# A change to a kernel

A Trainium2 kernel in raw Bass. Each change is traced through the code before it is run; then its result is given, and at the end why.

## The inputs

From the reference program:

~~~python
D_MODEL = 1024
BATCH = 1
SEQ = 1024
DEPTH = 1
MIX_WIDTH = D_MODEL
DA_HEADS = 4
DA_QK_DIM = 64
DA_V_DIM = 2 * DA_QK_DIM
DA_WIDTH = DA_HEADS * DA_V_DIM
Q_BLOCK = 128
ML_HEADS = 4
ML_QK_DIM = 64
ML_V_DIM = 128
ML_WIDTH = ML_HEADS * ML_V_DIM
ML_CONV = 4
ML_CHUNK = 64
FORGET_BIAS_LO = 3.0
FORGET_BIAS_HI = 6.0
REL_BUCKETS = 32
REL_MAX_DIST = 128
N_EXPERTS = 32
TOP_K = 4
D_FF = D_MODEL
SWIGLU_LIMIT = 7.0
SWIGLU_ALPHA = 1.702
MOE_BLOCK = 128
NORM_EPS = 1e-5
DA_Q_COLS = DA_HEADS * 2 * DA_QK_DIM
DA_K_COLS = DA_HEADS * 2 * DA_QK_DIM
DA_V_COLS = DA_WIDTH
ML_Q_COLS = ML_HEADS * ML_QK_DIM
ML_K_COLS = ML_HEADS * ML_QK_DIM
ML_V_COLS = ML_WIDTH
ML_O_COLS = ML_WIDTH
ML_GATE_COLS = 2 * ML_HEADS
IN_COLS = DA_Q_COLS + DA_K_COLS + DA_V_COLS + ML_Q_COLS + ML_K_COLS + ML_V_COLS + ML_O_COLS + ML_GATE_COLS
kernel_name = "hymba_diffattn_mlstm_moe_block"
_drawn_inputs = setup_inputs
def setup_inputs(seed: int = 0) -> dict:
    key = jax.random.key(seed)
    ks = jax.random.split(key, 24)
    def nrm(k, shape, s):
        return s * jax.random.normal(k, shape, jnp.float32)
    forget_b = jnp.linspace(FORGET_BIAS_LO, FORGET_BIAS_HI, ML_HEADS, dtype=jnp.float32)[None] + nrm(ks[10], (DEPTH, ML_HEADS), 0.1)
    input_b = nrm(ks[11], (DEPTH, ML_HEADS), 0.1)
    return {
        "x": jax.random.normal(ks[0], (BATCH, SEQ, D_MODEL), jnp.float32),
        "norm_attn_g": 1.0 + nrm(ks[1], (DEPTH, D_MODEL), 0.02),
        "w_in": nrm(ks[2], (DEPTH, D_MODEL, IN_COLS), D_MODEL ** -0.5),
        "rel_bias_table": nrm(ks[3], (REL_BUCKETS, DA_HEADS), 0.5),
        "lambda_q1": nrm(ks[4], (DEPTH, DA_QK_DIM), 0.1),
        "lambda_k1": nrm(ks[5], (DEPTH, DA_QK_DIM), 0.1),
        "lambda_q2": nrm(ks[6], (DEPTH, DA_QK_DIM), 0.1),
        "lambda_k2": nrm(ks[7], (DEPTH, DA_QK_DIM), 0.1),
        "diff_norm_g": 1.0 + nrm(ks[8], (DEPTH, DA_WIDTH), 0.02),
        "mlstm_conv_w": nrm(ks[9], (DEPTH, ML_CONV, ML_Q_COLS + ML_K_COLS), 0.5),
        "mlstm_conv_b": nrm(ks[12], (DEPTH, ML_Q_COLS + ML_K_COLS), 0.02),
        "mlstm_gate_b": jnp.concatenate([input_b, forget_b], axis=-1),
        "mlstm_o_b": nrm(ks[13], (DEPTH, ML_WIDTH), 0.1),
        "mlstm_norm_g": 1.0 + nrm(ks[14], (DEPTH, ML_WIDTH), 0.02),
        "w_out": nrm(ks[15], (DEPTH, MIX_WIDTH, D_MODEL), MIX_WIDTH ** -0.5),
        "norm_ffn_g": 1.0 + nrm(ks[16], (DEPTH, D_MODEL), 0.02),
        "router_w": nrm(ks[17], (DEPTH, D_MODEL, N_EXPERTS), D_MODEL ** -0.5),
        "router_b": nrm(ks[18], (DEPTH, N_EXPERTS), 0.01),
        "expert_w_gu": nrm(ks[19], (DEPTH, N_EXPERTS, D_MODEL, 2 * D_FF), D_MODEL ** -0.5),
        "expert_b_gu": nrm(ks[20], (DEPTH, N_EXPERTS, 2 * D_FF), 0.01),
        "expert_w_down": nrm(ks[21], (DEPTH, N_EXPERTS, D_FF, D_MODEL), D_FF ** -0.5),
        "expert_b_down": nrm(ks[22], (DEPTH, N_EXPERTS, D_MODEL), 0.01),
        "final_norm_g": 1.0 + nrm(ks[23], (D_MODEL,), 0.02),
    }
def setup_inputs(seed=0):
    import zlib
    import numpy as np
    out = dict(_drawn_inputs(seed))
    spreads = {}
    factors = {'expert_b_gu': 8.0, 'expert_b_down': 8.0, 'final_norm_g': 2.91}
    for name, (base, spread) in spreads.items():
        noise = np.random.default_rng([zlib.crc32(name.encode()), seed]).standard_normal(out[name].shape)
        drawn = base * np.exp(spread * noise) if base else spread * noise
        out[name] = __import__('jax').numpy.asarray(drawn.astype(out[name].dtype))
    for name, factor in factors.items():
        out[name] = (out[name] * factor).astype(out[name].dtype)
    return out
~~~

## The kernel

This version passes the check below. Parts that the changes do not touch are left out, as marked.

~~~python
import math
from contextlib import ExitStack
import numpy as np
import concourse.bass as bass
from concourse import mybir
F32 = mybir.dt.float32
I32 = mybir.dt.int32
U32 = mybir.dt.uint32
ALU = mybir.AluOpType
ACT = mybir.ActivationFunctionType
AX = mybir.AxisListType.X
P = 128
SEQ = 1024
D = 1024
NT = SEQ // P
KD = D // P
HALF = 512
DAH, DQ, DV = 4, 64, 128
MLH = 4
IN_COLS = 3080
EPS = 1e-5
REL_BUCKETS, REL_MAX_DIST = 32, 128
STRIP = SEQ + P - 1
MASKED = -1e30
N_EXP, TOP_K, D_FF = 32, 4, 1024
NF = D_FF // P
LIMIT, ALPHA = 7.0, 1.702
ITEM = 256
LISTS = SEQ // P
MAX_EXTRA = 15
ITEMS = N_EXP + MAX_EXTRA
ROUNDS = SEQ // ITEM - 1
WIDTHS = list(range(64, ITEM + 1, 16))
NO_ROW = 1 << 20
V_GA, V_GF, V_GD, V_GM, V_CW, V_CB, V_OB, V_ROWS = 0, 8, 16, 20, 24, 40, 44, 48
LAM_INIT = 0.8 - 0.6 * math.exp(-0.3 * 0)
def bucket_rows():
    rel = np.arange(SEQ - 1, -1, -1)
    exact = REL_BUCKETS // 2
    large = exact + (np.log(np.maximum(rel, 1).astype(np.float32) / exact) / math.log(REL_MAX_DIST / exact)
                     * (REL_BUCKETS - exact)).astype(np.int32)
    bucket = np.where(rel < exact, rel, np.minimum(large, REL_BUCKETS - 1))
    return (np.arange(REL_BUCKETS)[:, None] == bucket[None, :]).astype(np.float32)
class Steps:
    def __init__(self, eng, sem):
        self.eng, self.sem, self.n, self.base = eng, sem, 0, 0
    def do(self, ins):
        self.n += 1
        ins.then_inc(self.sem, 1)
        self.eng.wait_ge(self.sem, self.base + self.n)
def build(nc, x, norm_attn_g, w_in, rel_bias_table, lambda_q1, lambda_k1, lambda_q2, lambda_k2,
# ... lines 52 to 60 left out
    strip_dram = nc.dram_tensor("strip_dram", [DAH, STRIP + 1], F32).ap()
    h2_dram = nc.dram_tensor("h2_dram", [SEQ, D], F32).ap()
    y_dram = nc.dram_tensor("y_dram", [SEQ * TOP_K, D], F32).ap()
    list_dram = nc.dram_tensor("list_dram", [P * N_EXP * LISTS, 1], I32).ap()
    with ExitStack() as ctx:
        def sb(name, shape, dt=F32):
            return ctx.enter_context(nc.sbuf_tensor(name, shape, dt))
        def sem(name):
            return ctx.enter_context(nc.semaphore(name))
        PS = ctx.enter_context(nc.psum_tensor("PS", [P, 8, HALF], F32))
        def bank(b):
            return PS[:, b, :]
        def banks2(b):
            return PS[:, b:b + 2, :].rearrange("p b n -> p (b n)")
        unit = [sb(f"unit{i}", [P, 4128 if i == 0 else 4096]) for i in range(6)]
        pairA, pairB = sb("pairA", [P, 8192]), sb("pairB", [P, 8192])
        unit10, unit11 = sb("unit10", [P, 4096]), sb("unit11", [P, 4096])
        scratch = sb("scratch", [P, 1024])
        def kn(t, k=KD):
            return t.rearrange("p (k n) -> p k n", k=k)
        group_w = [kn(unit[i][:, 0:4096]) for i in (2, 3, 0, 1, 4, 5)]
        x_raw = kn(pairB[:, :])
        hT = kn(pairA[:, :])
        one_hot = unit11[0:REL_BUCKETS, 0:SEQ]
        strip_row = unit11[0:DAH, SEQ:SEQ + STRIP + 1]
        gate_w = kn(unit11[:, 3600:3888])
        vec_rows = unit11[0:V_ROWS, 3888:4016]
        ml_raw = kn(unit10[:, :], 4)
        ml_qk = kn(unit[2][:, :], 4)
        ml_sig = kn(unit[3][:, :], 4)
        da_q = kn(unit11[:, :], DAH)
        da_k = kn(pairB[:, 0:4096], DAH)
        da_v = kn(pairB[:, 4096:8192])
        gate_rows = pairB[:, 4096:5120]
        row_a, row_b, row_c = (pairB[0:MLH, 5120 + 1024 * i:6144 + 1024 * i] for i in range(3))
        row_g = pairB[0:MLH, 4096:5120]
        ml_v = unit[0][:, 0:NT * MLH * (DV + 1)].rearrange("p (t h d) -> p t h d", t=NT, h=MLH)
        o_gate = kn(unit[1][:, :], 4)
        m_wide = kn(unit[3][:, :], MLH)
        ml_decay = kn(unit10[:, 0:1024], 2)
        ml_w = kn(unit10[:, 1024:2048], 2)
        ml_e = kn(unit10[:, 2048:2304], 2)
        ml_h = unit10[:, 2304:2820].rearrange("p (h d) -> p h d", h=MLH)
        ml_hr = kn(unit10[:, 2820:3332], MLH)
        ml_sq = kn(unit10[:, 3332:3844], MLH)
        above = unit10[:, 3844:3972]
        pick = kn(scratch[:, 0:512], 4)
        lam_in = kn(scratch[:, 512:768], 4)
        flip = scratch[:, 768:768 + P]
        strip = kn(unit[4][:, :], DAH)
        prob = [[u[:, 0:1024], u[:, 1024:2048]] for u in (unit[3], unit10)]
        probT = kn(unit[3][:, 2048:3072], 2)
        da_o = kn(unit10[:, 2048:2560], DAH)
        da_sq = kn(unit10[:, 2560:3072], DAH)
        mixT = kn(pairA[:, :])
        w_o = [kn(unit[5][:, :], 4), kn(unit[2][:, :], 4)]
        x1 = kn(pairB[:, :])
        h2 = kn(unit10[:, 0:2048], 2)
        h2T = [kn(unit10[:, 2048 + 1024 * i:3072 + 1024 * i]) for i in range(2)]
        x_again = kn(unit11[:, 0:2048], 2)
        b_gu_rows = unit11[0:N_EXP, 2048:4096]
        chosen = scratch[:, :].rearrange("p (t c e) -> p t c e", t=NT, c=TOP_K)
        b_down = pairA[0:N_EXP, 6144:7168]
        g_allT = kn(pairA[0:N_EXP, 7168:8192])
        n_flags = ROUNDS * N_EXP
        flag, pos, pos2, val_e, val_c, val_n = (unit10[0:1, n_flags * i:n_flags * (i + 1)] for i in range(6))
        eq = kn(unit10[0:1, 1024:1024 + MAX_EXTRA * n_flags], MAX_EXTRA)
        pick_v = kn(unit10[0:1, 2560:2560 + MAX_EXTRA * n_flags], MAX_EXTRA)
        order = kn(unit11[0:1, 2048:2048 + MAX_EXTRA * n_flags], MAX_EXTRA)
        got = unit11[0:1, 3584:3584 + 64]
# ... lines 131 to 133 left out
        y_rows = kn(pairA[:, 6144:8192], 2)
        gu_w = [unit[i][:, 0:4096].rearrange("p (h k f) -> p h k f", h=2, k=KD) for i in range(4)]
        down_w = [kn(unit[4 + c // 2][:, 2048 * (c % 2):2048 * (c % 2) + 2048]) for c in range(4)]
        yT = kn(unit10[:, 2048:4096])
        glu_t = kn(unit10[:, 0:512], 2)
        glu_s = kn(unit10[:, 512:1024], 2)
        lin_b = kn(unit10[:, 1024:1536], 2)
        lin_c = kn(unit10[:, 1536:2048], 2)
        y_in = [unit[i][:, 0:4096].rearrange("p (c d) -> p c d", c=TOP_K) for i in range(4)]
        gain_wide = unit11[:, 0:1024]
        out_sb = kn(unit11[:, 1024:4096], 3)
        ident, ones, before = sb("ident", [P, P]), sb("ones", [P, P]), sb("before", [P, P])
        vec = sb("vec", [P, V_ROWS])
        gd_scaled = sb("gd_scaled", [P, DAH])
        gate_bias = sb("gate_bias", [64, 1])
        neg_half = sb("neg_half", [P, NT])
        ssq, rstd = sb("ssq", [P, NT]), sb("rstd", [P, NT])
        table = sb("table", [REL_BUCKETS, DAH])
        lam = sb("lam", [P, 4])
        a_col, em_col = sb("a_col", [P, NT, MLH]), sb("em_col", [P, NT, MLH])
# ... lines 154 to 216 left out
        def wide(ap, n):
            return ap.unsqueeze(len(ap.shape)).broadcast_to(list(ap.shape) + [n])
        def again(ap, n):
            return ap.unsqueeze(1).broadcast_to([ap.shape[0], n, ap.shape[1]])
        QKM, Q, K, V, MV, MO, GATE = range(7)
# ... lines 222 to 226 left out
        N_OUTS = len(outs)
# ... lines 228 to 230 left out
        ml_tile_end = [max(u for u, (t, _, _) in enumerate(ml_units) if t == n) + 1 for n in range(NT)]
        da_units = [(t, h) for t in range(NT) for h in range(DAH)]
        da_groups = []
        for t, h in da_units:
            da_groups.append([list(range(j, min(j + 4, t + 1))) for j in range(0, t + 1, 4)])
        N_SMALL = 7 + 2 + 1 + 1 + 4 + 1 + 1 + 2
        block = ctx.enter_context(nc.Block())
        @block.sync
        def _(sp):
# ... lines 240 to 252 left out
            sp.dma_start(w_o[0], w_out_k[:, 0:4, :]).then_inc(w_out_in0, 16)
            sp.wait_ge(ml_h_done, len(ml_units))
            sp.dma_start(w_o[1], w_out_k[:, 4:8, :]).then_inc(w_out_in1, 16)
            def load_gu(c, e):
                for h in range(2):
                    sp.dma_start(gu_w[c][:, h], w_gu[e, h, :, :, 256 * c:256 * c + 256]).then_inc(gu_in[c], 16)
            def load_down(c, e):
                sp.dma_start(down_w[c], w_down[e, :, :, 256 * c:256 * c + 256]).then_inc(down_in[c], 16)
# ... lines 261 to 282 left out
            def item_weights(i, e):
                for c in range(4):
                    sp.wait_ge(gu_done, 8 * (i - 1) + 2 * c + 2)
                    load_gu(c, e)
                for c in range(4):
                    sp.wait_ge(yT_ps, 8 * (i - 1) + 2 * c + 3)
                    load_down(c, e)
# ... lines 290 to 309 left out
            for i in range(3):
                sp.wait_ge(out_sent[i], 16 * len(range(i, NT, 3)))
        @block.gpsimd
        def _(pool):
# ... lines 314 to 367 left out
            for t in range(NT):
                for c in range(TOP_K):
                    pool.indirect_dma_start(
                        out=list_dram, out_offset=bass.IndirectOffsetOnAxis(ap=where[:, t, c:c + 1], axis=0),
                        in_=row_id[:, t, c:c + 1], in_offset=None).then_inc(list_out, 16)
            last_x, last_y = pool.to_reg(SEQ - 1), pool.to_reg(SEQ * TOP_K - 1)
            def gather(i):
                for b in range(2):
                    pool.indirect_dma_start(
                        out=xg[:, b, :], out_offset=None, in_=h2_dram,
                        in_offset=bass.IndirectOffsetOnAxis(ap=cur_x[:, b:b + 1], axis=0),
                        bounds_check=last_x, oob_is_err=False).then_inc(xg_in, 16)
# ... lines 380 to 406 left out
        def _(pe):
# ... lines 408 to 413 left out
            def turn_x(t):
                pe.wait_ge(x_scaled, t + 1)
                if t >= 2:
                    pe.wait_ge(hT_ready, t - 1)
                for k in range(KD):
                    ins = pe.transpose(bank(4 + 2 * (t % 2) + k // 4)[:, P * (k % 4):P * (k % 4) + P],
                                       x_raw[:, t, P * k:P * k + P], ident[:, :])
                ins.then_inc(x_turned, 1)
            def project(o):
# ... lines 423 to 433 left out
                for k in range(KD):
                    if kind in (V, MV):
                        ps, lhs, rhs = bank(o % 4), hT[:, k, P * b:P * b + P], group_w[kind][:, k, :]
                    elif kind == GATE:
                        ps, lhs, rhs = bank(o % 4)[0:36, :], gate_w[:, k, :], hT[:, k, HALF * a:HALF * a + HALF]
                    else:
                        ps, lhs = bank(o % 4), group_w[kind][:, k, P * b:P * b + P]
                        rhs = hT[:, k, HALF * a:HALF * a + HALF]
# ... lines 442 to 451 left out
            pe.wait_ge(em_ready, 1)
            for n, row in enumerate((row_c, row_b)):
                for t in range(NT):
                    ins = pe.transpose(bank(4)[:, 32 * n + 4 * t:32 * n + 4 * t + 4], row[:, P * t:P * t + P],
# ... lines 456 to 472 left out
            def ml_scores(u):
                t, h, js = ml_units[u]
                pe.wait_ge(ml_w_ready, u - 1) if u >= 2 else None
                lo = 64 * (h % 2)
                for n, j in enumerate(js):
                    ins = pe.matmul(bank(u % 2)[:, P * n:P * n + P], ml_qk[lo:lo + 64, 2 + h // 2, P * j:P * j + P],
                                    ml_qk[lo:lo + 64, h // 2, P * t:P * t + P], start=True, stop=True)
                ins.then_inc(ml_s_done, 1)
            def ml_sums(u):
                t, h, js = ml_units[u]
                pe.wait_ge(ml_w_ready, u + 1)
                if h == 0 and js[0] == 0 and t >= 2:
                    pe.wait_ge(ml_h_read, t - 1)
                for n, j in enumerate(js):
                    c = (DV + 1) * (h % 2)
                    ins = pe.matmul(bank(2 + 2 * (t % 2) + h // 2)[:, c:c + DV + 1], ml_w[:, u % 2, P * n:P * n + P],
                                    ml_v[:, j, h, :], start=(j == 0), stop=(j == t))
                ins.then_inc(ml_h_done, 1)
            def ml_turn(t):
                pe.wait_ge(ml_norm_ready, t + 1)
                pe.wait_ge(ml_mixed, t) if t else None
                for h in range(MLH):
                    ins = pe.transpose(bank(7)[:, P * h:P * h + P], ml_hr[:, h, :], ident[:, :])
                ins.then_inc(ml_turned, 1)
            pe.wait_ge(qk_done, 4)
            pe.wait_ge(proj_evac, N_OUTS)
            pe.wait_ge(v_ones, 1)
            ml_scores(0)
            for u in range(len(ml_units)):
                if u + 1 < len(ml_units):
                    ml_scores(u + 1)
                ml_sums(u)
                for t in range(NT - 1):
                    if u == ml_tile_end[t] + 1:
                        ml_turn(t)
            ml_turn(NT - 1)
            turned = [0]
            def da_logit(u):
                t, h = da_units[u]
                for m in range(2):
                    if u:
                        pe.wait_ge(da_max, 2 * u - 1 + m)
                    for c in range(0, t + 1, 4):
                        w = P * min(4, t + 1 - c)
                        ins = pe.matmul(bank(2 * m + c // 4)[:, 0:w], da_q[64 * m:64 * m + 64, h, P * t:P * t + P],
                                        da_k[64 * m:64 * m + 64, h, P * c:P * c + w], start=True, stop=True)
                    ins.then_inc(da_logits, 1)
            def da_values(u):
                t, h = da_units[u]
                pe.wait_ge(da_a_ready, u + 1)
                first = turned[0]
                for n, js in enumerate(da_groups[u]):
                    g = first + n
                    if g >= 2:
                        pe.wait_ge(da_aT_ready, g - 1)
                    for i, j in enumerate(js):
                        ins = pe.transpose(bank(4 + g % 2)[:, P * i:P * i + P], prob[u % 2][0][:, P * j:P * j + P],
                                           ident[:, :])
                    ins.then_inc(da_aT_ps, 1)
                if h == 0 and t >= 1:
                    pe.wait_ge(da_o_read, t)
                for n, js in enumerate(da_groups[u]):
                    g = first + n
                    pe.wait_ge(da_aT_ready, g + 1)
                    for i, j in enumerate(js):
                        ins = pe.matmul(bank(6)[:, P * h:P * h + P], probT[:, g % 2, P * i:P * i + P],
                                        da_v[:, j, P * h:P * h + P], start=(j == 0), stop=(j == t))
                ins.then_inc(da_o_done, 1)
                turned[0] += len(da_groups[u])
            def da_turn(t):
                pe.wait_ge(da_norm_ready, t + 1)
                pe.wait_ge(ml_mixed, NT)
                if t:
                    pe.wait_ge(da_mixed, t)
                for h in range(DAH):
                    ins = pe.transpose(bank(7)[:, P * h:P * h + P], da_o[:, h, :], ident[:, :])
                ins.then_inc(da_turned, 1)
            pe.wait_ge(ml_h_read, NT)
            da_logit(0)
            for u in range(len(da_units)):
                if u + 1 < len(da_units):
                    da_logit(u + 1)
                da_values(u)
                if u % DAH == 1 and u > DAH:
                    da_turn(u // DAH - 1)
            da_turn(NT - 1)
            def out_project(t):
                if t == 0:
                    pe.wait_ge(w_out_in0, 16)
                    pe.wait_ge(w_out_in1, 16)
                    pe.wait_ge(da_mixed, NT)
                if t >= 2:
                    pe.wait_ge(x1_ready, t - 1)
                for half in range(2):
                    for k in range(KD):
                        ins = pe.matmul(bank(2 * (t % 2) + half), mixT[:, k, P * t:P * t + P],
                                        w_o[k // 4][:, k % 4, HALF * half:HALF * half + HALF],
                                        start=(k == 0), stop=(k == KD - 1))
                ins.then_inc(out_proj_done, 1)
# ... lines 572 to 597 left out
            for t in range(NT):
                for s in range(t + 1):
                    pe.matmul(bank(7)[:, 32 * t:32 * t + 32], (before if s == t else ones)[:, :], mask[:, s, :],
                              start=(s == 0), stop=(s == t))
            for s in range(NT):
# ... lines 603 to 618 left out
            def turn_rows(i):
                pe.wait_ge(xg_in, 32 * i + 32)
                for q in range(4):
                    for k in range(2):
                        for b in range(2):
                            ins = pe.transpose(bank(2 + q)[:, 256 * k + P * b:256 * k + P * b + P],
                                               xg[:, b, P * (2 * q + k):P * (2 * q + k) + P], ident[:, :])
                    ins.then_inc(xT_ps, 1)
            def by_width(n, widths, body):
                if len(widths) == 1:
                    body(widths[0])
                    return
                mid = len(widths) // 2
                with pe.If(n <= widths[mid - 1]):
                    by_width(n, widths[:mid], body)
                with pe.Else():
                    by_width(n, widths[mid:], body)
# ... lines 636 to 647 left out
                    def gate_up(w):
                        for j in range(NF):
                            if j % 2 == 0:
                                pe.wait_ge(gu_in[j // 2], 32 * i + 32)
                            pe.wait_ge(glu_read, 8 * i + j + 1)
                            for h in range(2):
                                for k in range(KD):
                                    ins = pe.matmul(bank(j % 2)[:, 256 * h:256 * h + w],
                                                    gu_w[j // 2][:, h, k, P * (j % 2):P * (j % 2) + P],
                                                    xT[:, k, 0:w], start=(k == 0), stop=(k == KD - 1))
                            ins.then_inc(gu_done, 1)
# ... lines 659 to 671 left out
                    def item(w):
                        gate_up(w)
                        pe.wait_ge(y_evac, 4 * i + 1)
                        turn_rows(i + 1)
                        down(w)
# ... lines 677 to 686 left out
        def _(act):
# ... lines 688 to 708 left out
            for half in range(2):
                act.activation(strip_row[:, HALF * half:HALF * half + HALF], bank(1 + half)[0:DAH, :],
                               ACT.Copy).then_inc(strip_row_ready, 1)
            for o, (kind, a, b) in enumerate(outs):
                act.wait_ge(proj_done, o + 1)
# ... lines 714 to 716 left out
                if kind == QKM:
                    ins = act.activation(ml_raw[:, b, cols], bank(o % 4), ACT.Copy)
                elif kind == GATE:
                    ins = act.activation(gate_rows[0:36, cols], bank(o % 4)[0:36, :], ACT.Identity,
                                         bias=gate_bias[0:36, :])
                elif kind == Q:
                    if (a, b) == (0, 0):
                        act.wait_ge(strip_out, 16)
                    ins = act.activation(da_q[:, b, cols], bank(o % 4), ACT.Copy, scale=DQ ** -0.5)
                elif kind == K:
                    ins = act.activation(da_k[:, b, cols], bank(o % 4), ACT.Copy)
                elif kind == V:
                    if b == 0:
                        act.wait_ge(cols_ready, 2)
                        act.wait_ge(wide_ready, 8)
                    ins = act.activation(da_v[:, b, :], bank(o % 4), ACT.Copy)
                elif kind == MV:
                    ins = act.activation(ml_v[:, b, :, 0:DV], kn(bank(o % 4), MLH), ACT.Copy)
                else:
                    ins = act.activation(o_gate[:, b, cols], bank(o % 4), ACT.Sigmoid,
                                         bias=vec[:, V_OB + b:V_OB + b + 1])
# ... lines 738 to 747 left out
                if o + 1 == after_group[K]:
# ... lines 749 to 751 left out
                    for n in range(8):
                        act.wait_ge(wide_ps, n + 1)
                        act.activation(m_wide[:, n // 2, HALF * (n % 2):HALF * (n % 2) + HALF], bank(6 + n % 2),
                                       ACT.Copy).then_inc(wide_ready, 1)
            for n in range(8):
                act.wait_ge(strip_flipped, n + 1)
                act.activation(strip[:, n // 2, HALF * (n % 2):HALF * (n % 2) + HALF], bank(6 + n % 2),
                               ACT.Copy).then_inc(strip_ready, 1)
            act.wait_ge(lam_ready, 1)
            act.activation(lam[:, 2:4], lam[:, 0:2], ACT.Exp).then_inc(lam_exp, 1)
            for u, (t, h, js) in enumerate(ml_units):
                if u >= 2:
                    act.wait_ge(ml_w_ready, u - 1)
                for n, j in enumerate(js):
                    if j == t:
                        act.wait_ge(ml_e_ready, MLH * t + h + 1)
                        src, bias = ml_e[:, (MLH * t + h) % 2, :], 0.0
                        ins = act.activation(ml_decay[:, u % 2, P * n:P * n + P], src, ACT.Exp, scale=-1.0)
                    else:
                        ins = act.activation(ml_decay[:, u % 2, P * n:P * n + P], m_wide[:, h, P * t:P * t + P],
                                             ACT.Exp, bias=a_col[:, j, h:h + 1], scale=-1.0)
                ins.then_inc(ml_d_ready, 1)
            def da_exps(u):
                t, h = da_units[u]
                w = P * (t + 1)
                for m in range(2):
                    act.wait_ge(da_max, 2 * u + m + 1)
                    p = prob[u % 2][m][:, 0:w]
                    act.activation(p, p, ACT.Exp, bias=small[:, 8 + 4 * (u % 2) + m:9 + 4 * (u % 2) + m],
                                   accum_out=small[:, 10 + 4 * (u % 2) + m:11 + 4 * (u % 2) + m]).then_inc(da_exp, 1)
            g = 0
            da_exps(0)
            for u in range(len(da_units)):
                if u + 1 < len(da_units):
                    da_exps(u + 1)
                for js in da_groups[u]:
                    act.wait_ge(da_aT_ps, g + 1)
                    w = P * len(js)
                    act.activation(probT[:, g % 2, 0:w], bank(4 + g % 2)[:, 0:w], ACT.Copy).then_inc(da_aT_ready, 1)
                    g += 1
            for t in range(NT):
                act.wait_ge(top_ready, t + 1)
                act.activation(gate[:, t, :], top8[:, 0:TOP_K], ACT.Exp, bias=small[:, 16:17],
                               accum_out=small[:, 17:18]).then_inc(gate_exp, 1)
            act.sem_inc(yT_evac, 2)
            act.sem_inc(y_evac, 1)
            act.sem_inc(lin_read, 2)
            act.sem_inc(y_sent, 1)
            act.wait_ge(items_ready, 1)
            last = act.value_load(n_items[0:1, 0:1], min_val=N_EXP, max_val=ITEMS)
            with act.Fori(0, ITEMS) as i:
                with act.If(i < last):
                    act.wait_ge(cur_b_ready, i + 1)
# ... lines 805 to 813 left out
                    for m in range(KD):
                        act.wait_ge(yT_ps, 8 * i + m + 2)
                        act.activation(yT[:, m, :], bank(6 + m % 2)[:, 0:ITEM], ACT.Copy).then_inc(yT_evac, 1)
                    act.wait_ge(y_sent, i + 1)
                    for q in range(4):
                        act.wait_ge(y_ps, 4 * i + q + 2)
                        act.activation(y_rows[:, q // 2, HALF * (q % 2):HALF * (q % 2) + HALF], bank(2 + q),
                                       ACT.Copy).then_inc(y_evac, 1)
        @block.vector
        def _(dve):
            step = Steps(dve, dve_step)
            junk = unit11[:, 2560:3584]
            def square_sum(t, src):
                step.do(dve.tensor_tensor_reduce(junk, src[:, t, :], src[:, t, :],
                                                 1.0, 0.0, ALU.mult, ALU.add, ssq[:, t:t + 1]))
                dve.tensor_scalar(ssq[:, t:t + 1], ssq[:, t:t + 1], 1.0 / D, EPS, ALU.mult, ALU.add).then_inc(mean_sq, 1)
            dve.wait_ge(x_in[0], 16)
            square_sum(0, x_raw)
            for t in range(NT):
# ... lines 833 to 835 left out
                dve.wait_ge(rstd_ready, t + 1)
                dve.tensor_scalar(x_raw[:, t, :], x_raw[:, t, :], rstd[:, t:t + 1], None, ALU.mult).then_inc(x_scaled, 1)
                if t == 0:
                    dve.wait_ge(vec_ps, 1)
# ... lines 840 to 848 left out
            for n in range(2):
                step.do(dve.tensor_tensor_reduce(lam_in[:, 2 * n, :], lam_in[:, 2 * n, :], lam_in[:, 2 * n + 1, :], 1.0, 0.0,
                                                 ALU.mult, ALU.add, lam[:, n:n + 1]))
            dve.tensor_scalar(gd_scaled[:, :], vec[:, V_GD:V_GD + 4], 1.0 - LAM_INIT, None,
                              ALU.mult).then_inc(lam_ready, 1)
            dve.wait_ge(log_f_part, 1)
            step.do(dve.tensor_scalar(row_b, gate_rows[32:36, :], 0.0, None, ALU.min))
            step.do(dve.tensor_tensor(row_b, row_b, row_a, ALU.subtract))
            def running(src, dst, op):
                s = 1
                while s < SEQ:
                    dve.tensor_tensor(dst[:, s:], src[:, s:], src[:, :SEQ - s], op)
                    step.do(dve.tensor_copy(dst[:, 0:s], src[:, 0:s]))
                    src, dst = dst, src
                    s *= 2
            running(row_b, row_a, ALU.add)
            step.do(dve.tensor_tensor(row_c, row_g, row_b, ALU.subtract))
            step.do(dve.tensor_scalar(row_a, row_c, 0.0, None, ALU.max))
            running(row_a, row_g, ALU.max)
            dve.tensor_tensor(row_b, row_b, row_a, ALU.add).then_inc(em_in, 1)
            dve.wait_ge(proj_evac, after_group[GATE])
            for m in range(4):
                def tap(n):
                    return vec[:, V_CW + 4 * n + m:V_CW + 4 * n + m + 1]
                step.do(dve.tensor_scalar(ml_qk[:, m, :], ml_raw[:, m, :], tap(3), vec[:, V_CB + m:V_CB + m + 1],
                                          ALU.mult, ALU.add))
                for s in range(1, 4):
                    ins = dve.scalar_tensor_tensor(out=ml_qk[:, m, s:], in0=ml_raw[:, m, :SEQ - s], scalar=tap(3 - s),
                                                   in1=ml_qk[:, m, s:], op0=ALU.mult, op1=ALU.add)
                    if s < 3:
                        step.do(ins)
                    else:
                        ins.then_inc(conv_done, 1)
            for m in range(4):
                dve.wait_ge(sig_done, m + 1)
                dve.scalar_tensor_tensor(out=ml_qk[:, m, :], in0=ml_qk[:, m, :], scalar=1.0 if m < 2 else DQ ** -0.5,
                                         in1=ml_sig[:, m, :], op0=ALU.mult, op1=ALU.mult).then_inc(qk_done, 1)
            dve.wait_ge(cols_ps, 1)
            dve.tensor_copy(a_col[:, :, :], kn(bank(4)[:, 0:32])).then_inc(cols_ready, 1)
            dve.tensor_copy(em_col[:, :, :], kn(bank(4)[:, 32:64])).then_inc(cols_ready, 1)
            dve.wait_ge(proj_evac, N_OUTS)
            dve.memset(ml_v[:, :, :, DV:DV + 1], 1.0).then_inc(v_ones, 1)
            step.do(dve.tensor_tensor(o_gate, o_gate, wide(vec[:, V_GM:V_GM + 4], SEQ), ALU.mult))
            dve.wait_ge(lam_exp, 1)
            step.do(dve.tensor_tensor(lam[:, 0:1], lam[:, 3:4], lam[:, 2:3], ALU.subtract))
            step.do(dve.tensor_scalar(lam[:, 1:2], lam[:, 0:1], -LAM_INIT, None, ALU.add))
            def head_mean_square(src, sq):
                step.do(dve.tensor_tensor(sq, src, src, ALU.mult))
                step.do(dve.tensor_reduce(small[:, 0:4], sq, AX, ALU.add))
                dve.tensor_scalar(small[:, 0:4], small[:, 0:4], 1.0 / DV, EPS, ALU.mult, ALU.add).then_inc(mean_sq, 1)
            def ml_finish(t):
                dve.wait_ge(ml_h_done, ml_tile_end[t])
                for b in range(2):
                    ins = dve.tensor_copy(ml_h[:, 2 * b:2 * b + 2, :],
                                          bank(2 + 2 * (t % 2) + b)[:, 0:2 * (DV + 1)].rearrange("p (h d) -> p h d", h=2))
                ins.then_inc(ml_h_read, 1)
                dve.wait_ge(ml_h_read, t + 1)
                step.do(dve.scalar_tensor_tensor(out=small[:, 20:24], in0=ml_h[:, :, DV], scalar=-1.0,
                                                 in1=ml_h[:, :, DV], op0=ALU.mult, op1=ALU.max))
                step.do(dve.tensor_tensor(small[:, 20:24], small[:, 20:24], em_col[:, t, :], ALU.max))
                step.do(dve.reciprocal(small[:, 24:28], small[:, 20:24]))
                dve.wait_ge(ml_turned, t) if t else None
                step.do(dve.tensor_tensor(ml_hr, ml_h[:, :, 0:DV], wide(small[:, 24:28], DV), ALU.mult))
                head_mean_square(ml_hr, ml_sq)
                dve.wait_ge(rstd_ready, NT + t + 1)
                dve.tensor_tensor(ml_hr, ml_hr, wide(small[:, 4:8], DV), ALU.mult).then_inc(ml_norm_ready, 1)
            def ml_mix(t):
                dve.wait_ge(ml_turned, t + 1)
                dve.tensor_tensor(mixT[:, 4:8, P * t:P * t + P], kn(bank(7), 4), o_gate[:, :, P * t:P * t + P],
                                  ALU.mult).then_inc(ml_mixed, 1)
            for u, (t, h, js) in enumerate(ml_units):
                if js[-1] == t:
                    dve.wait_ge(consts, 8)
                    n = MLH * t + h
                    if n >= 2:
                        dve.wait_ge(ml_d_ready, u - 1)
                    dve.scalar_tensor_tensor(out=ml_e[:, n % 2, :], in0=m_wide[:, h, P * t:P * t + P],
                                             scalar=a_col[:, t, h:h + 1], in1=above, op0=ALU.subtract,
                                             op1=ALU.max).then_inc(ml_e_ready, 1)
                dve.wait_ge(ml_s_done, u + 1)
                dve.wait_ge(ml_d_ready, u + 1)
                if u >= 2:
                    dve.wait_ge(ml_h_done, u - 1)
                w = P * len(js)
                dve.tensor_tensor(ml_w[:, u % 2, 0:w], bank(u % 2)[:, 0:w], ml_decay[:, u % 2, 0:w],
                                  ALU.mult).then_inc(ml_w_ready, 1)
                for n in range(NT - 1):
                    if u == ml_tile_end[n]:
                        ml_finish(n)
                    if u == ml_tile_end[n] + 2:
                        ml_mix(n)
            ml_finish(NT - 1)
            ml_mix(NT - 1)
            def da_softmax_in(u):
                t, h = da_units[u]
                w = P * (t + 1)
                s = 8 + 4 * (u % 2)
                if u == 0:
                    dve.wait_ge(strip_ready, 8)
                if u >= 2:
                    dve.wait_ge(da_aT_ps, sum(len(x) for x in da_groups[:u - 1]))
                for m in range(2):
                    dve.wait_ge(da_logits, 2 * u + m + 1)
                    step.do(dve.tensor_tensor_reduce(prob[u % 2][m][:, 0:w], banks2(2 * m)[:, 0:w],
                                                     strip[:, h, SEQ - w:SEQ], 1.0, 3 * MASKED, ALU.add, ALU.max,
                                                     small[:, 28 + m:29 + m]))
                    dve.tensor_scalar(small[:, s + m:s + m + 1], small[:, 28 + m:29 + m], -1.0, None,
                                      ALU.mult).then_inc(da_max, 1)
            def da_combine(u):
                t, h = da_units[u]
                w = P * (t + 1)
                s = 8 + 4 * (u % 2)
                dve.wait_ge(da_exp, 2 * u + 2)
                if u:
                    dve.wait_ge(da_a_ready, u)
                step.do(dve.reciprocal(small[:, 20:22], small[:, s + 2:s + 4]))
                step.do(dve.tensor_tensor(small[:, 22:23], small[:, 21:22], lam[:, 1:2], ALU.mult))
                p0, p1 = prob[u % 2][0][:, 0:w], prob[u % 2][1][:, 0:w]
                step.do(dve.tensor_scalar(p1, p1, small[:, 22:23], None, ALU.mult))
                dve.scalar_tensor_tensor(out=p0, in0=p0, scalar=small[:, 20:21], in1=p1, op0=ALU.mult,
                                         op1=ALU.add).then_inc(da_a_ready, 1)
            def da_finish(t):
                dve.wait_ge(da_o_done, DAH * t + DAH)
                if t:
                    dve.wait_ge(da_turned, t)
                dve.tensor_copy(da_o, kn(bank(6), DAH)).then_inc(da_o_read, 1)
                dve.wait_ge(da_o_read, t + 1)
                head_mean_square(da_o, da_sq)
                dve.wait_ge(rstd_ready, 2 * NT + t + 1)
                dve.tensor_tensor(da_o, da_o, wide(small[:, 4:8], DV), ALU.mult).then_inc(da_norm_ready, 1)
            def da_mix(t):
                dve.wait_ge(da_turned, t + 1)
                dve.tensor_tensor(mixT[:, 0:4, P * t:P * t + P], kn(bank(7), 4), wide(gd_scaled[:, :], P),
                                  ALU.mult).then_inc(da_mixed, 1)
            da_softmax_in(0)
            for u in range(len(da_units)):
                if u + 1 < len(da_units):
                    da_softmax_in(u + 1)
                da_combine(u)
                if u % DAH == 0 and u:
                    da_finish(u // DAH - 1)
                if u % DAH == 2 and u > DAH:
                    da_mix(u // DAH - 1)
            da_finish(NT - 1)
            da_mix(NT - 1)
            def residual(t):
                dve.wait_ge(out_proj_done, t + 1)
                dve.wait_ge(x_again_in[t % 2], 16 * (t // 2 + 1))
                dve.tensor_tensor(x1[:, t, :], banks2(2 * (t % 2)), x_again[:, t % 2, :], ALU.add).then_inc(x1_ready, 1)
                dve.wait_ge(x1_ready, t + 1)
                if t >= 2:
                    dve.wait_ge(h2_out[t % 2], 16 * (t // 2))
                step.do(dve.tensor_tensor_reduce(h2[:, t % 2, :], x1[:, t, :], x1[:, t, :], 1.0, 0.0, ALU.mult, ALU.add,
                                                 ssq[:, t:t + 1]))
                dve.tensor_scalar(ssq[:, t:t + 1], ssq[:, t:t + 1], 1.0 / D, EPS, ALU.mult, ALU.add).then_inc(mean_sq, 1)
                dve.wait_ge(rstd_ready, 3 * NT + t + 1)
                dve.tensor_scalar(h2[:, t % 2, :], x1[:, t, :], rstd[:, t:t + 1], None, ALU.mult).then_inc(h2_ready, 1)
                for kb in range(2):
                    dve.wait_ge(h2_turned, 2 * t + kb + 1)
                    dve.tensor_tensor(h2T[t % 2][:, 4 * kb:4 * kb + 4, :], kn(bank(4 + kb), 4),
                                      wide(vec[:, V_GF + 4 * kb:V_GF + 4 * kb + 4], P), ALU.mult).then_inc(h2T_ready, 1)
            def choose(t):
# ... lines 1011 to 1016 left out
                step.do(dve.tensor_copy(idxf[:, t, :], idx8[:, 0:TOP_K]))
                dve.tensor_scalar(small[:, 16:17], top8[:, 0:1], -1.0, None, ALU.mult).then_inc(top_ready, 1)
                for c in range(TOP_K):
                    ins = dve.tensor_scalar(chosen[:, t, c, :], lanes[:, :], idxf[:, t, c:c + 1], None, ALU.is_equal)
                step.do(ins)
                step.do(dve.tensor_reduce(mask[:, t, :], chosen[:, t, :, :].rearrange("p c e -> p e c"), AX, ALU.add))
                dve.wait_ge(gate_exp, t + 1)
                step.do(dve.reciprocal(small[:, 18:19], small[:, 17:18]))
                step.do(dve.tensor_scalar(gate[:, t, :], gate[:, t, :], small[:, 18:19], None, ALU.mult))
                step.do(dve.tensor_scalar(g_all[:, t, :], chosen[:, t, 0, :], gate[:, t, 0:1], None, ALU.mult))
                for c in range(1, TOP_K):
                    ins = dve.scalar_tensor_tensor(out=g_all[:, t, :], in0=chosen[:, t, c, :], scalar=gate[:, t, c:c + 1],
# ... lines 1029 to 1047 left out
            step.do(dve.tensor_scalar(slot_lo[:, :, :], slot_i[:, :, :], P - 1, 8, ALU.bitwise_and, ALU.logical_shift_left))
            step.do(dve.tensor_scalar(slot_i[:, :, :], slot_i[:, :, :], 7, None, ALU.logical_shift_right))
            step.do(dve.tensor_tensor(slot[:, :, :], slot_i[:, :, :], slot_lo[:, :, :], ALU.add))
            dve.scalar_tensor_tensor(out=where[:, :, :], in0=idxf[:, :, :], scalar=float(LISTS), in1=slot[:, :, :],
# ... lines 1052 to 1055 left out
            for t in range(NT):
                dve.wait_ge(down_bias_done, t + 1)
                dve.tensor_tensor(x1[:, t, :], x1[:, t, :], banks2(2 * (t % 2)), ALU.add).then_inc(x1_full, 1)
            R, N = ROUNDS, ROUNDS * N_EXP
            dve.wait_ge(item_iotas, 3)
# ... lines 1061 to 1077 left out
            for i, (val, tab) in enumerate(((val_e, item_e), (val_c, item_col), (val_n, item_n))):
# ... lines 1079 to 1081 left out
                dve.memset(tab[0:1, ITEMS:ITEMS + 1], 0)
            dve.tensor_scalar(n_items[:, :], src[:, N - 1:N], float(N_EXP), None, ALU.add).then_inc(items_ready, 1)
            dve.wait_ge(list_in, 16)
            step.do(dve.tensor_scalar(x_idx[:, :], y_idx[:, :], 2, None, ALU.logical_shift_right))
# ... lines 1086 to 1092 left out
            def take_xT(i):
                for q in range(4):
                    dve.wait_ge(xT_ps, 4 * i + q + 1)
                    dve.tensor_tensor(xT[:, 2 * q:2 * q + 2, :], kn(bank(2 + q), 2),
                                      wide(vec[:, V_GF + 2 * q:V_GF + 2 * q + 2], ITEM), ALU.mult).then_inc(xT_evac, 1)
# ... lines 1098 to 1148 left out
_INS = ['x', 'norm_attn_g', 'w_in', 'rel_bias_table', 'lambda_q1', 'lambda_k1', 'lambda_q2', 'lambda_k2',
# ... lines 1150 to 1152 left out
def kernel(**inputs):
# ... lines 1154 to 1157 left out
    for name, a in [(n, inputs[n]) for n in _INS] + [("buckets", bucket_rows())]:
        a = np.ascontiguousarray(a)
        arrays[f"in_{name}_dram"] = a
        args.append(nc.dram_tensor(f"in_{name}_dram", a.shape, mybir.dt.from_np(a.dtype), kind="ExternalInput").ap())
    args.append(nc.dram_tensor("out_0_dram", (1, SEQ, D), F32, kind="ExternalOutput").ap())
# ... lines 1163 to 1166 left out
~~~

## The check

Each version is built for the chip and then run in the instruction-level simulator with its race detector on. The run must end, and the outputs must be finite and agree with the reference within bounds. A version can fail by a data race, a semaphore race, a deadlock, NaN or inf, wrong values, a read of memory that it has not written, or a refusal by the build. The simulator fills memory that was never written with NaN and refuses most reads of bytes that still belong to an earlier tile.

## Change 1, to the kernel above

~~~diff
--- before.py
+++ after.py
@@ -109,6 +109,7 @@
         flip = scratch[:, 768:768 + P]
         strip = kn(unit[4][:, :], DAH)
         prob = [[u[:, 0:1024], u[:, 1024:2048]] for u in (unit[3], unit10)]
+        prob.append([u[:, 3072:4096] for u in (unit[3], unit10)])
         probT = kn(unit[3][:, 2048:3072], 2)
         da_o = kn(unit10[:, 2048:2560], DAH)
         da_sq = kn(unit10[:, 2560:3072], DAH)
@@ -505,10 +506,11 @@
                 for t in range(NT - 1):
                     if u == ml_tile_end[t] + 1:
                         ml_turn(t)
-            ml_turn(NT - 1)
             turned = [0]
             def da_logit(u):
                 t, h = da_units[u]
+                if u == 0:
+                    pe.wait_ge(ml_h_read, NT)
                 for m in range(2):
                     if u:
                         pe.wait_ge(da_max, 2 * u - 1 + m)
@@ -526,7 +528,7 @@
                     if g >= 2:
                         pe.wait_ge(da_aT_ready, g - 1)
                     for i, j in enumerate(js):
-                        ins = pe.transpose(bank(4 + g % 2)[:, P * i:P * i + P], prob[u % 2][0][:, P * j:P * j + P],
+                        ins = pe.transpose(bank(4 + g % 2)[:, P * i:P * i + P], prob[u % 3][0][:, P * j:P * j + P],
                                            ident[:, :])
                     ins.then_inc(da_aT_ps, 1)
                 if h == 0 and t >= 1:
@@ -547,14 +549,15 @@
                 for h in range(DAH):
                     ins = pe.transpose(bank(7)[:, P * h:P * h + P], da_o[:, h, :], ident[:, :])
                 ins.then_inc(da_turned, 1)
-            pe.wait_ge(ml_h_read, NT)
             da_logit(0)
-            for u in range(len(da_units)):
-                if u + 1 < len(da_units):
-                    da_logit(u + 1)
-                da_values(u)
-                if u % DAH == 1 and u > DAH:
-                    da_turn(u // DAH - 1)
+            ml_turn(NT - 1)
+            for u in range(1, len(da_units) + 2):
+                if u < len(da_units):
+                    da_logit(u)
+                if u >= 2:
+                    da_values(u - 2)
+                    if u % DAH == 0 and u > DAH:
+                        da_turn(u // DAH - 2)
             da_turn(NT - 1)
             def out_project(t):
                 if t == 0:
@@ -776,15 +779,14 @@
                 w = P * (t + 1)
                 for m in range(2):
                     act.wait_ge(da_max, 2 * u + m + 1)
-                    p = prob[u % 2][m][:, 0:w]
+                    p = prob[u % 3][m][:, 0:w]
                     act.activation(p, p, ACT.Exp, bias=small[:, 8 + 4 * (u % 2) + m:9 + 4 * (u % 2) + m],
                                    accum_out=small[:, 10 + 4 * (u % 2) + m:11 + 4 * (u % 2) + m]).then_inc(da_exp, 1)
             g = 0
-            da_exps(0)
-            for u in range(len(da_units)):
-                if u + 1 < len(da_units):
-                    da_exps(u + 1)
-                for js in da_groups[u]:
+            for u in range(len(da_units) + 2):
+                if u < len(da_units):
+                    da_exps(u)
+                for js in (da_groups[u - 2] if u >= 2 else ()):
                     act.wait_ge(da_aT_ps, g + 1)
                     w = P * len(js)
                     act.activation(probT[:, g % 2, 0:w], bank(4 + g % 2)[:, 0:w], ACT.Copy).then_inc(da_aT_ready, 1)
@@ -938,18 +940,17 @@
                     if u == ml_tile_end[n] + 2:
                         ml_mix(n)
             ml_finish(NT - 1)
-            ml_mix(NT - 1)
             def da_softmax_in(u):
                 t, h = da_units[u]
                 w = P * (t + 1)
                 s = 8 + 4 * (u % 2)
                 if u == 0:
                     dve.wait_ge(strip_ready, 8)
-                if u >= 2:
-                    dve.wait_ge(da_aT_ps, sum(len(x) for x in da_groups[:u - 1]))
+                if u >= 3:
+                    dve.wait_ge(da_aT_ps, sum(len(x) for x in da_groups[:u - 2]))
                 for m in range(2):
                     dve.wait_ge(da_logits, 2 * u + m + 1)
-                    step.do(dve.tensor_tensor_reduce(prob[u % 2][m][:, 0:w], banks2(2 * m)[:, 0:w],
+                    step.do(dve.tensor_tensor_reduce(prob[u % 3][m][:, 0:w], banks2(2 * m)[:, 0:w],
                                                      strip[:, h, SEQ - w:SEQ], 1.0, 3 * MASKED, ALU.add, ALU.max,
                                                      small[:, 28 + m:29 + m]))
                     dve.tensor_scalar(small[:, s + m:s + m + 1], small[:, 28 + m:29 + m], -1.0, None,
@@ -963,7 +964,7 @@
                     dve.wait_ge(da_a_ready, u)
                 step.do(dve.reciprocal(small[:, 20:22], small[:, s + 2:s + 4]))
                 step.do(dve.tensor_tensor(small[:, 22:23], small[:, 21:22], lam[:, 1:2], ALU.mult))
-                p0, p1 = prob[u % 2][0][:, 0:w], prob[u % 2][1][:, 0:w]
+                p0, p1 = prob[u % 3][0][:, 0:w], prob[u % 3][1][:, 0:w]
                 step.do(dve.tensor_scalar(p1, p1, small[:, 22:23], None, ALU.mult))
                 dve.scalar_tensor_tensor(out=p0, in0=p0, scalar=small[:, 20:21], in1=p1, op0=ALU.mult,
                                          op1=ALU.add).then_inc(da_a_ready, 1)
@@ -981,14 +982,16 @@
                 dve.tensor_tensor(mixT[:, 0:4, P * t:P * t + P], kn(bank(7), 4), wide(gd_scaled[:, :], P),
                                   ALU.mult).then_inc(da_mixed, 1)
             da_softmax_in(0)
-            for u in range(len(da_units)):
-                if u + 1 < len(da_units):
-                    da_softmax_in(u + 1)
-                da_combine(u)
-                if u % DAH == 0 and u:
+            ml_mix(NT - 1)
+            for u in range(1, len(da_units) + 1):
+                da_combine(u - 1)
+                if u < len(da_units):
+                    da_softmax_in(u)
+                if u % DAH == 3 and u > DAH:
                     da_finish(u // DAH - 1)
-                if u % DAH == 2 and u > DAH:
-                    da_mix(u // DAH - 1)
+                if u % DAH == 1 and u > 2 * DAH:
+                    da_mix(u // DAH - 2)
+            da_mix(NT - 2)
             da_finish(NT - 1)
             da_mix(NT - 1)
             def residual(t):
~~~

### Trace

1. Hunks in order.
 - `prob.append(...)`: a third probability buffer, `prob[2]` = `unit[3][:, 3072:4096]` and `unit10[:, 3072:4096]`.
 - PE, end of the ML loop: `ml_turn(NT - 1)` leaves its place; `da_logit(0)` takes over the wait on `ml_h_read`.
 - PE `da_values`: transposes read `prob[u % 3][0]`.
 - PE main loop: `da_logit(0)`, `ml_turn(7)`, then u = 1..33 with `da_logit(u)`, `da_values(u - 2)`, and `da_turn(u // 4 - 2)` at u = 8, 12, ..., 32.
 - ACT: `da_exps` uses `u % 3`; probT evacuation lags by two units.
 - DVE: `ml_mix(7)` moves behind `da_softmax_in(0)`; the `da_aT_ps` wait becomes `u >= 3`, `da_groups[:u - 2]`; `prob` uses `u % 3`.
 - DVE main loop: u = 1..32 with `da_combine(u - 1)`, `da_softmax_in(u)`, `da_finish` at u = 7, 11, ..., 31, `da_mix` at u = 9, ..., 29, then `da_mix(6)`, `da_finish(7)`, `da_mix(7)`.

2. Bytes under `prob[2]`. `unit[3][:, 3072:4096]` is `m_wide` head 3. `unit10[:, 3072:4096]` covers part of `ml_hr` (2820:3332), `ml_sq` (3332:3844) and `above` (3844:3972). Could `da_softmax_in(2)` overwrite live data? ACT reads `m_wide` only in the ML units, and DVE has passed `dve.wait_ge(ml_d_ready, u + 1)` for every unit. PE reads `ml_hr` in `ml_turn(7)`, and `ml_mix(7)` waits `ml_turned` >= 8 before u = 1 begins. `above` and `ml_sq` are read by DVE, earlier. `da_o` (2048:2560) and `da_sq` (2560:3072) end exactly where `prob[2][1]` begins; `probT` (2048:3072 of `unit[3]`) ends at 3072. No overlap.

3. Start-up. Does moving `ml_turn(7)` behind `da_logit(0)` clash or lock? `da_logit(0)` writes banks 0 and 2 (t = 0, `bank(2 * m + c // 4)`). Bank 2 was read by an ML copy, closed by `pe.wait_ge(ml_h_read, NT)`. Bank 0's DVE readers are covered by `pe.wait_ge(ml_w_ready, u + 1)` in the last `ml_sums`. DVE: `ml_finish(7)` raises `ml_h_read` to 8, then `da_softmax_in(0)` waits `da_logits` 1 and 2, which need only that. PE then runs `ml_turn(7)`, needing `ml_norm_ready` 8 (given in `ml_finish(7)`) and `ml_mixed` 7. DVE's `ml_mix(7)` follows. The start closes.

4. Reuse of `prob[u % 3]`. `da_softmax_in(3)` overwrites `prob[0]`, last read by the transposes of unit 0. The wait is `sum(len(x) for x in da_groups[:1])`, unit 0's groups. For general u it covers units 0..u-3. The `p1` half is read only by DVE's own combine, which is a `step.do`. Closed.

5. Columns of `small`, still indexed by `u % 2`. `da_softmax_in(u)` rewrites the negated maxima last read by `da_exps(u - 2)`; DVE has by then run `da_combine(u - 1)`, which waits `da_exp` >= 2u. `da_exps(u)` rewrites the sums of unit u - 2 only after `da_max` of unit u, behind that combine on DVE. Two slots suffice.

6. First trips.
 - PE u = 1: `da_logit(1)` waits `da_max` 1, 2, from softmax 0.
 - DVE u = 1: `da_combine(0)` waits `da_exp` 2, then `da_softmax_in(1)` waits `da_logits` 3, 4.
 - PE u = 2: `da_logit(2)` waits `da_max` 3, 4, then `da_values(0)` waits `da_a_ready` 1.
 - ACT u = 2: `da_exps(2)`, then the evacuation of unit 0.
 Each need is served by an earlier position. Units 0 to 3 have t = 0, so the wait on `da_o_read` in `da_values` is skipped there.

7. First trip with t = 1. `da_units[4]` is (1, 0), so `da_values(4)` executes
 `if h == 0 and t >= 1: pe.wait_ge(da_o_read, t)`
 with the value 1. Its place is PE u = 6: `da_logit(6)`, then `da_values(4)`. The transposes for unit 4 come before this wait, so `da_aT_ps` reaches 5. After `da_logit(6)` the count of `da_logits` is 14.
 Which instruction raises `da_o_read` to 1? In the printed code only `da_finish(0)`: `dve.tensor_copy(da_o, kn(bank(6), DAH)).then_inc(da_o_read, 1)`. A hidden initial increment is contradicted by `dve.wait_ge(da_o_read, t + 1)` right after that copy, which uses the count to confirm its own completion.

8. Place of `da_finish(0)`. The condition `u % DAH == 3 and u > DAH` first holds at DVE u = 7, giving `u // DAH - 1` = 0. In that iteration the order is `da_combine(6)`, `da_softmax_in(7)`, `da_finish(0)`. Can `da_softmax_in(7)` finish while PE sits in `da_values(4)`? Its first inner wait is `dve.wait_ge(da_logits, 2 * u + m + 1)` = 15. The fifteenth increment is issued by `da_logit(7)`, at PE u = 7, behind `da_values(4)` in PE's stream. The Trainium skill gives each engine its own instruction stream, and its reorder window pulls only weight loads ahead while matmuls stay in program order, so `da_logit(7)` cannot pass the blocked wait.
 The cycle: PE at `da_o_read` >= 1 needs DVE's `da_finish(0)`; DVE at `da_logits` >= 15 needs PE's `da_logit(7)`.

9. Does DVE certainly get that far and no further? `da_combine(6)` needs `da_exp` 14; ACT u = 6 runs `da_exps(6)` once `da_max` is 14, and `da_softmax_in(6)` had logits 13, 14 from PE u = 6. Then `da_softmax_in(7)` waits `da_aT_ps` for `da_groups[:5]` = 5, met by unit 4's transposes. DVE stops at `da_logits` 15. ACT evacuates unit 4, then at u = 7 `da_exps(7)` waits `da_max` 15 for ever. No engine can break the knot.

10. Remaining places. The lag at every later t would be the same: `da_values(4t)` at PE u = 4t + 2, `da_finish(t - 1)` at DVE u = 4t + 3 behind `da_softmax_in(4t + 3)`. `da_turn(0)` at PE u = 8 and `da_mix(0)` at DVE u = 9 are never reached. The earlier order placed `da_finish(0)` at DVE u = 4 after `da_softmax_in(5)`, whose `da_logit(5)` preceded `da_values(4)` on PE, so it had no such cycle.

11. Weighing: the buffer, start-up and slot checks of steps 2 to 6 show no race or foreign data before unit 4. The cycle of steps 7 to 9 holds on every schedule, since it rests only on program order on PE and DVE. The forecast is a hang at PE u = 6 against DVE u = 7.

Verdict before the run: it deadlocks (chance of passing: 3 in 100).

### Result

The version deadlocked.

~~~text
DeadlockException: Deadlock detected!
simulate(): machine quiescent with 41 timeline(s) still parked — deadlock:
  core 0 I-1802: parked on SemWait { wait: SyncWait { sync_type: semaphore, id: 160, ant_name: Some("da_o_read"), wait_mode: sem_ge_imm, wait_value: Some(1), wait_reg: None }, receive_overhead_ns: 12 }
  core 0 I-439: parked on SemWait { wait: SyncWait { sync_type: semaphore, id: 122, ant_name: Some("mean_sq"), wait_mode: sem_ge_imm, wait_value: Some(17), wait_reg: None }, receive_overhead_ns: 35 }
  core 0 I-6928: parked on SemWait { wait: SyncWait { sync_type: semaphore, id: 154, ant_name: Some("da_max"), wait_mode: sem_ge_imm, wait_value: Some(15), wait_reg: None }, receive_overhead_ns: 8 }
[cut]
~~~

## Trying a fix

Steps 7 to 9 found it: the PE wait `da_o_read` >= 1 is in `da_values(4)`; ACT's `da_max` >= 15 is unit 7's; `mean_sq` >= 17 awaits `da_finish(0)`. Placing `da_finish` at remainder 2 puts it before `da_softmax_in(7)`, after everything it needs.

~~~diff
--- before.py
+++ after.py
@@ -988,5 +988,5 @@
                 if u < len(da_units):
                     da_softmax_in(u)
-                if u % DAH == 3 and u > DAH:
+                if u % DAH == 2 and u > DAH:
                     da_finish(u // DAH - 1)
                 if u % DAH == 1 and u > 2 * DAH:
~~~

`da_finish(t)` now runs at DVE u = 4t + 6, behind `da_softmax_in(4t + 6)`, whose logits PE issues before the blocked `da_values(4t + 4)`. It needs `da_values(4t + 3)` at PE u = 4t + 5 and `da_turn(t - 1)` at PE u = 4t + 4, both earlier. `da_mix(t - 1)` at u = 4t + 5 still precedes `da_turn(t)`. The remaining risk is a left-out load into `unit[3]` whose wait does not cover `prob[2]`; that looks small. Chance of passing: 90 in 100.

The patched version passed the check.

The run confirms that the deadlock is gone and that no race or wrong value appears behind it (simulator only, not on a chip). The patch cures the fault and adds no wait. The third buffer and the two-unit lag stay; `da_finish` gives up one DVE iteration of distance from the values it reads. The forecast's risk about a load into `unit[3]` was a guess at left-out lines, and the check found none. No other printed place needs the same change.

## Why change 1 failed

The deciding rule is program order in the code: on an in-order engine, an increment that stands behind a wait cannot serve a waiter which must itself finish first. In the starting kernel `da_finish(0)` followed `da_softmax_in(5)`, and PE issued `da_logit(5)` before `da_values(4)`. The Trainium skill (debugging hangs) counts unsatisfiable semaphore waits as a cause of hangs, so a chip would hang too.

The trace in hindsight. Steps 7 and 8 decided it, with the right cause; step 9's `da_exps(7)` fits the message.

Step 4 is false where it says the p1 half "is read only by DVE's own combine, which is a `step.do`". ACT's in-place Exp reads it as well, and the last read, the `scalar_tensor_tensor`, carries `.then_inc(da_a_ready, 1)`. Reuse stays ordered, because the transposes counted by `da_aT_ps` first waited for `da_a_ready`.

The result bears out step 7, which ruled out a hidden initial increment: `da_o_read` never reached 1. No second fault was named, and the patched version showed none.

To carry over. When a software pipeline is deepened on several in-order engines, take each wait and check that the increment it needs does not stand behind another wait that, directly or through further engines, needs work issued after the first wait on its own engine. Start at the first unit where a conditional wait fires, and check the later units and the end of the loop as well.
